# A change to a kernel

A Trainium2 kernel in Tile. Each change is traced through the code before it is run; then its result is given, and at the end why.

## The inputs

From the reference program:

~~~python
D_MODEL = 2048
BATCH = 1
SEQ = 256
DEPTH = 1
N_MEM = 256
RET_HEADS = 8
RET_QK_DIM = 128
RET_V_DIM = 256
D_RET_QK = RET_HEADS * RET_QK_DIM
D_RET_V = RET_HEADS * RET_V_DIM
RET_CHUNK = 128
RNN_WIDTH = D_MODEL
RNN_BLOCKS = 16
RNN_BLOCK = RNN_WIDTH // RNN_BLOCKS
RNN_CONV = 4
RG_C = 8.0
XA_HEADS = 4
XA_HEAD_DIM = D_MODEL // XA_HEADS
D_FF = 5632
FFN_CONV = 3
ROPE_BASE = 10000.0
NORM_EPS = 1e-6
GN_EPS = 1e-5
MAX_POS_OFFSET = 1024
kernel_name = "hybrid_retention_rglru_gated_merge"
~~~

The reference program's inputs, by name, type and shape:

~~~text
x: float32 [1, 256, 2048]
mem: float32 [1, 256, 2048]
positions: int32 [1, 256]
norm_mix_w: float32 [1, 2048]
w_in: float32 [1, 2048, 14336]
ret_gn_w: float32 [1, 2048]
rnn_conv_w: float32 [1, 4, 2048]
rnn_conv_b: float32 [1, 2048]
rg_w_a: float32 [1, 16, 128, 128]
rg_b_a: float32 [1, 2048]
rg_w_x: float32 [1, 16, 128, 128]
rg_b_x: float32 [1, 2048]
rg_lambda: float32 [1, 2048]
w_proj_ret: float32 [1, 2048, 2048]
w_proj_rnn: float32 [1, 2048, 2048]
w_mix_out: float32 [1, 2048, 2048]
norm_xa_w: float32 [1, 2048]
norm_mem_w: float32 [1, 2048]
xa_w_q: float32 [1, 2048, 2048]
xa_w_k: float32 [1, 2048, 2048]
xa_w_v: float32 [1, 2048, 2048]
xa_w_o: float32 [1, 2048, 2048]
norm_ffn_w: float32 [1, 2048]
ffn_w_up: float32 [1, 2048, 11264]
ffn_conv_w: float32 [1, 3, 11264]
ffn_conv_b: float32 [1, 11264]
ffn_w_down: float32 [1, 5632, 2048]
final_norm_w: float32 [2048]
~~~

## The kernel

This version passes the check below. Parts that the changes do not touch are left out, as marked.

~~~python
from contextlib import ExitStack
import numpy as np
import concourse.bass as bass
import concourse.tile as tile
from concourse import mybir
from concourse._compat import with_exitstack
F32 = mybir.dt.float32
F32R = mybir.dt.float32r
I32 = mybir.dt.int32
AF = mybir.ActivationFunctionType
ALU = mybir.AluOpType
AX = mybir.AxisListType
P = 128
D = 2048
S = 256
NT = D // P
HEADS = 8
DK = 128
DV = 256
XH = 4
XD = D // XH
FF = 5632
NF = FF // P
BW = 512
KC = 4
KH = 2
RAW_BUFS = 3
PART_BUFS = 3
AHEAD = 2
WARM = 8
URGENT = 5
EPS = 1e-6
GN_EPS = 1e-5
FF_PARTS = [4, 4, 3]
O_Q, O_K, O_V, O_G = 0, 1024, 2048, 4096
O_XR, O_YR, O_GA, O_GB = 6144, 8192, 10240, 12288
C_ID, C_INVF, C_SIGN, C_DEC = 0, 128, 129, 130
C_WIDTH = 130 + HEADS * S
def constants():
# ... lines 40 to 46 left out
    c[:, C_SIGN] = np.where(np.arange(P) < half, 1.0, -1.0)
    rel = np.arange(S, dtype=np.float64)[None, :] - np.arange(P, dtype=np.float64)[:, None]
    for h in range(HEADS):
        lg = np.log1p(-(2.0 ** (-5.0 - h)))
        dec = np.where(rel >= 0, np.exp(lg * np.maximum(rel, 0.0)), 0.0) * DK**-0.5
        c[:, C_DEC + h * S : C_DEC + (h + 1) * S] = dec
    return c
def weight_plan():
    w0 = "w_in"
    plan = []
    for g in range(2):
        for c in (O_Q, O_K):
            plan += [(w0, 0, NT, c + g * BW), (w0, 0, NT, O_V + g * 1024 + (c == O_K) * BW)]
        plan += [(w0, 0, NT, O_G + g * 1024 + b * BW) for b in range(2)]
    for b in range(4):
        plan += [(w0, 0, NT, c + b * BW) for c in (O_XR, O_YR)]
    for c, w in ((O_GB, "w_proj_rnn"), (O_GA, "w_proj_ret")):
        for b in range(4):
            plan += [(w0, 0, NT, c + b * BW), (w, 0, NT, b * BW)]
    plan += [("w_mix_out", 0, NT, b * BW) for b in range(4)]
    plan += [(w, 0, NT, b * BW) for b in range(4) for w in ("xa_w_k", "xa_w_q")]
    plan += [(w, 0, NT, b * BW) for w in ("xa_w_v", "xa_w_o") for b in range(4)]
    b0 = 0
    for nb_ in FF_PARTS:
        for b in range(b0, b0 + nb_):
            plan += [("ffn_w_up", 0, NT, c + b * BW) for c in (0, FF)]
        plan += [("ffn_w_down", b0 * BW, 4 * nb_, b * BW) for b in range(4)]
        b0 += nb_
    return plan
def weight_stream(inputs):
    out = []
    for name, row, nk, c in weight_plan():
        w = np.asarray(inputs[name])[0]
        for k in range(0, nk, KC):
            r = row + k * P
            out.append(w[r : r + KC * P, c : c + BW].reshape(KC, P, BW).transpose(1, 0, 2))
    return np.ascontiguousarray(np.stack(out))
@with_exitstack
def hybrid_layer(
    ctx: ExitStack,
    tc: tile.TileContext,
    x: bass.AP,
    mem: bass.AP,
    positions: bass.AP,
    rg_w_a: bass.AP,
    rg_w_x: bass.AP,
    final_norm_w: bass.AP,
    wall: bass.AP,
    consts: bass.AP,
    x_t: bass.AP,
# ... lines 97 to 99 left out
):
    nc = tc.nc
    act, dve, pe, pool, sp = nc.scalar, nc.vector, nc.tensor, nc.gpsimd, nc.sync
    cp = ctx.enter_context(tc.tile_pool(name="cp", bufs=1))
    wp = ctx.enter_context(tc.tile_pool(name="wp", bufs=2))
    bp = ctx.enter_context(tc.tile_pool(name="bp", bufs=27))
    tp = ctx.enter_context(tc.tile_pool(name="tp", bufs=10))
    sp_ = ctx.enter_context(tc.tile_pool(name="sp", bufs=2))
    pm = ctx.enter_context(tc.tile_pool(name="pm", bufs=3, space=bass.MemoryType.PSUM))
    px = ctx.enter_context(tc.tile_pool(name="px", bufs=2, space=bass.MemoryType.PSUM))
    count = [0]
    def nm(s):
        count[0] += 1
        return f"{s}_{count[0]}"
    def big(shape, dt=F32, s="b"):
        return bp.tile(shape, dt, tag="big", name=nm(s))
    def tmp(s="t"):
        return tp.tile([P, 2, S], F32, tag="tmp", name=nm(s))
    def acc():
        return pm.tile([P, 2, BW], F32, tag="acc", name=nm("acc"))
    def small(shape=(P, 2, S)):
        return px.tile(list(shape), F32, tag="sm", name=nm("sm"))
    def load_rows(src, c, cs=slice(0, BW), t=None):
        if t is None:
            t = big([P, 2, BW], s="nat")
        rows = src[0].rearrange("(t p) d -> p t d", p=P)
        sp.dma_start(out=t[:, :, cs], in_=rows[:, :, c * BW + cs.start : c * BW + cs.stop])
        return t
    NF2 = 2 * NF
    pa = cp.tile([P, P], F32, name="pa")
    pb = cp.tile([P, 80], F32, name="pb")
    pf = cp.tile([P, 4, NF2], F32, name="pf")
    act.dma_start(out=pa[:, 0:16], in_=by_feature[:, 0:16])
    cid = cp.tile([P, C_DEC], F32, name="cid")
# ... lines 134 to 136 left out
    ones = cp.tile([P, P], F32, name="ones")
    dve.memset(ones, 1.0)
    mhalf = cp.tile([P, 8], F32, name="mhalf")
    dve.memset(mhalf, -0.5)
    early = sp_.tile([P, 1], F32, tag="pt3", bufs=2, name="early")
    act.activation(early, ones[:, 0:1], AF.Identity, scale=ones[:, 1:2])
    warm = px.tile([P, 2, S], F32, tag="sm", name="warm")
    for _ in range(WARM):
        pe.matmul(warm[:, 0, 0:P], ones, ones, start=True, stop=True)
    plan = weight_plan()
    stream = [(row + k * P, c) for w, row, nk, c in plan for k in range(0, nk, KC)]
    assert len(stream) == wall.shape[0]
    ahead, taken, gemms = [], [0], [0]
    xin = []
    def load_x(n):
        while len(xin) < n:
            t = big([P, 2, BW], s="nat")
            rows = x[0].rearrange("(t p) d -> p t d", p=P)
            c = len(xin) * BW
            act.dma_start(out=t, in_=rows[:, :, c : c + BW])
            xin.append(t)
    def prefetch(n):
        while len(ahead) < n and taken[0] < len(stream):
            row, c = stream[taken[0]]
            src = wall[taken[0]]
            taken[0] += 1
            raw = wp.tile([P, KC, BW], F32, tag="raw", bufs=RAW_BUFS, name=nm("raw"))
            first = taken[0] == 1
            if taken[0] <= 4:
                xs.load(2 * taken[0] - 1)
            pieces = ((0, 1), (1, 2), (2, 4)) if first else ((0, 2), (2, 4)) if taken[0] <= 3 else ((0, 4),)
            for a, b in pieces:
                sp.dma_start(out=raw[:, a:b, :], in_=src[:, a:b, :])
                if first and a == 0:
                    sp.dma_start(out=xs.rest[0], in_=xs.rest[1])
                elif first and a == 1 or a == 0 and taken[0] <= 4:
                    xs.load(2 * taken[0])
            if taken[0] == 5:
                sp.dma_start(out=cid, in_=consts[:, 0:C_DEC])
                sp.dma_start(out=pa[:, 16:P], in_=by_feature[:, 16:P])
                sp.dma_start(out=pb, in_=by_feature[:, P : P + 80])
            if taken[0] == 7:
                sp.dma_start(out=pf.rearrange("p a n -> p (a n)"), in_=by_feature[:, P + 80 :])
            hi = wp.tile([P, KC, BW], F32R, tag="hi", bufs=PART_BUFS, name=nm("hi"))
            lo = wp.tile([P, KC, BW], F32R, tag="lo", bufs=PART_BUFS, name=nm("lo"))
            for a, b in pieces:
                if taken[0] <= 4:
                    xs[2 * (taken[0] - 1) + (b - 1) // KH]
                if first and b <= KH:
                    dve.tensor_copy(hi[:, a:b], raw[:, a:b])
                else:
                    act.copy(hi[:, a:b], raw[:, a:b])
                dve.tensor_tensor(
                    out=lo[:, a:b], in0=raw[:, a:b], in1=hi[:, a:b].bitcast(F32), op=ALU.subtract
                )
            parts = [(hi[:, k : k + KH], lo[:, k : k + KH]) for k in range(0, KC, KH)]
            ahead.append(((row, c), parts))
            if taken[0] >= 4:
                load_x(min(4, 2 * (taken[0] - 3)))
    pending, step = [], [0]
    def later(n, fn):
        pending.append((step[0] + n + 1, fn))
    def chunks(nk, w, row, c):
        w_, row_, nk_, c_ = plan[gemms[0]]
        assert (row_, nk_, c_) == (row, nk, c) and w_ == w, (gemms[0], row, nk, c)
        gemms[0] += 1
        for k in range(0, nk, KC):
            prefetch(1)
            (r_, c_), parts = ahead.pop(0)
            assert (r_, c_) == (row + k * P, c)
            prefetch(AHEAD)
            yield k, parts
            step[0] += 1
            due = [p for p in pending if p[0] <= step[0]]
            pending[:] = [p for p in pending if p[0] > step[0]]
            for _, fn in due:
                fn()
    def gemm_t(w, row, st, nk, col):
        accs = [acc(), acc()]
        first = gemms[0] == 0
        phase = 0
        for k0, parts in chunks(nk, w, row, col):
            last = k0 + KC >= nk
            tiles = [(kk, j) for j in range(2) for kk in range(KC)]
            if first and k0 == 0:
                runs = [[(t, pr, kk, j) for t in (0, 1)] for pr in range(2) for kk in range(KC) for j in range(2)]
            elif last:
                runs = [[(t, pr, kk, j) for kk, j in tiles] for pr in range(2) for t in (1 - pr, pr)]
            else:
                runs = [[(t, pr, kk, j) for pr in range(2) for kk, j in tiles] for t in (phase, 1 - phase)]
                phase = 1 - phase
            for i, run in enumerate(runs):
                for t, pr, kk, j in run:
                    k = k0 + kk
                    sx = st[k // 2][:, k % 2, :]
                    part = parts[kk // KH][t][:, kk % KH, (2 * pr + j) * P : (2 * pr + j + 1) * P]
                    a = accs[pr][:, j, :]
                    if t == 1:
                        a, sx = a[:, S:BW], sx[:, 0:S]
                    pe.matmul(
                        a, part, sx, start=k == 0 and t == 0, stop=k == nk - 1 and t == 0, skip_group_check=True
                    )
                if i + 1 == len(runs) // 2 and not last:
                    st[(k0 + KC) // 2 + 1]
        return accs
    def products_n(o, sx, hi, lo, tt, start, stop):
        h = sx[:, tt * P : (tt + 1) * P]
        l = sx[:, S + tt * P : S + (tt + 1) * P]
        pe.matmul(o, h, hi, start=start, stop=False)
        pe.matmul(o, l, hi, start=False, stop=False)
        pe.matmul(o, h, lo, start=False, stop=stop)
    def gemm_n(w, row, st, nk, col):
        a = acc()
        for k0, parts in chunks(nk, w, row, col):
            for tt in range(2):
                for kk in range(KC):
                    k = k0 + kk
                    hi, lo = (t[:, kk % KH, :] for t in parts[kk // KH])
                    products_n(a[:, tt, :], st[k // 2][:, k % 2, :], hi, lo, tt, k == 0, k == nk - 1)
        return a
    def product(o, l, r, start, stop):
        for i, (a, b) in enumerate(((l[0], r[0]), (l[0], r[1]), (l[1], r[0]))):
            pe.matmul(o, a, b, start=start and i == 0, stop=stop and i == 2, skip_group_check=True)
    def halves(t, j, cs=slice(0, S)):
        return t[:, j, cs], t[:, j, S + cs.start : S + cs.stop]
    def transposed(rows):
        for k in range(0, rows.shape[2], 2 * P):
            t = small()
            for j in range(2):
                for tt in range(2):
                    pe.transpose(
                        t[:, j, tt * P : (tt + 1) * P], rows[:, tt, k + j * P : k + (j + 1) * P], ident
                    )
            yield t
    def joined(a, s="j"):
        c = tmp("c")
        o = tmp(s)
        with tc.high_priority(URGENT):
            act.copy(c, a[:, :, S:BW])
            dve.tensor_tensor(out=o, in0=a[:, :, 0:S], in1=c, op=ALU.add)
        return o
    def split_pair(src, scale=None):
        t = big([P, 2, BW], F32R, s="s")
        if scale is None:
            act.copy(t[:, :, 0:S], src)
            dve.tensor_tensor(out=t[:, :, S:BW], in0=src, in1=t[:, :, 0:S].bitcast(F32), op=ALU.subtract)
        else:
            act.mul(t[:, :, 0:S], src, scale)
            dve.scalar_tensor_tensor(
                out=t[:, :, S:BW], in0=src, scalar=scale, in1=t[:, :, 0:S].bitcast(F32),
                op0=ALU.mult, op1=ALU.subtract,
            )
        return t
    def split_rows(a, r):
        hi, lo = (big([P, 2, BW], F32R, s="v") for _ in range(2))
        for tt in range(2):
            c = r[:, tt : tt + 1]
            act.mul(hi[:, tt, :], a[:, tt, :], c)
            dve.scalar_tensor_tensor(
                out=lo[:, tt, :], in0=a[:, tt, :], scalar=c, in1=hi[:, tt, :].bitcast(F32),
                op0=ALU.mult, op1=ALU.subtract,
            )
        return hi, lo
    def split_cols(src, wcol):
        t = big([P, 2, BW], F32R, s="s")
        for j in range(2):
            act.activation(t[:, j, 0:S], src[:, j, :], AF.Identity, scale=wcol(j))
            dve.scalar_tensor_tensor(
                out=t[:, j, S:BW], in0=src[:, j, :], scalar=wcol(j), in1=t[:, j, 0:S].bitcast(F32),
                op0=ALU.mult, op1=ALU.subtract,
            )
        return t
    half_rs0 = cp.tile([P, 2], F32, name="half_rs0")
    def col(t, base):
        return lambda i: t[:, base + i : base + i + 1]
    p_mix, p_cb = col(pa, 0), col(pa, 80)
    def p_cw(i, t):
        return pa[:, 16 + i * 16 + t : 17 + i * 16 + t]
    p_xa, p_mem, p_ffn = (col(pb, b) for b in (32, 48, 64))
    def spread_tokens(r):
        diag = tmp("diag")
        bc = small((P, S))
        for tt in range(2):
            dve.tensor_scalar_mul(diag[:, 0, tt * P : (tt + 1) * P], ident, r[:, tt : tt + 1])
            pe.matmul(
                bc[:, tt * P : (tt + 1) * P], ones, diag[:, 0, tt * P : (tt + 1) * P], start=True, stop=True
            )
        act.copy(rsb, bc)
    def rsqrt_small(ap, n, scale, eps):
        v = sp_.tile([P, n], F32, tag="rv", bufs=4, name=nm("rv"))
        dve.tensor_scalar(out=v, in0=ap, scalar1=scale, scalar2=eps, op0=ALU.mult, op1=ALU.add)
        o = sp_.tile([P, n], F32, tag="ro", bufs=5, name=nm("ro"))
        pool.tensor_tensor(out=o, in0=v, in1=mhalf[:, 0:n], op=ALU.pow)
        return o
    class Pairs(list):
        def __init__(self, src, wcol):
            self.src, self.wcol, self.raw = src, wcol, []
        def load(self, n):
            while len(self.raw) < n:
                k2 = len(self.raw)
                t = tmp("xt")
                src = self.src[:, 2 * k2 : 2 * k2 + 2, :]
                if k2 == 0 and self is xs:
                    sp.dma_start(out=t[:, 0, :], in_=src[:, 0, :])
                    self.rest = (t[:, 1, :], src[:, 1, :])
                else:
                    sp.dma_start(out=t, in_=src)
                self.raw.append(t)
        def __getitem__(self, i):
            while len(self) <= i:
                k2 = len(self)
                self.load(min(NT // 2, k2 + 2))
                self.append(split_cols(self.raw[k2], lambda j: self.wcol(2 * k2 + j)))
            return list.__getitem__(self, i)
    xs = Pairs(x_t, p_mix)
    qjoin = [joined(t, "q") for t in gemm_t("w_in", 0, xs, NT, O_Q)]
    posi = big([P, S], I32, s="posi")
    sp.dma_start(out=posi, in_=positions[0].partition_broadcast(P))
    def rms(rows, pin=False):
        ss = sp_.tile([P, 2, 4], F32, tag="ss0", name=nm("ss"))
        for c in range(4):
            for tt in range(2):
                junk = tp.tile([P, BW], F32, tag="tmp", name=nm("junk"))
                i = act.activation(junk, rows[c][:, tt, :], AF.Square, accum_out=ss[:, tt, c : c + 1])
                if pin:
                    tc.keep_in_program_order(i)
        var = sp_.tile([P, 2], F32, tag="var", name=nm("var"))
        dve.tensor_reduce(out=var, in_=ss, axis=AX.X, op=ALU.add)
        return rsqrt_small(var, 2, 1.0 / D, EPS)
    rs0 = rms(xin, pin=True)
    dve.tensor_scalar_mul(half_rs0, rs0, 0.5)
    rsb = cp.tile([P, S], F32, name="rsb")
    rsb2 = rsb[:, None, :].to_broadcast([P, 2, S])
    def scaled(a, s):
        z = joined(a, s)
        dve.tensor_tensor(out=z, in0=z, in1=rsb2, op=ALU.mult)
        return z
    half_gn = pb[:, 16:32]
    dve.tensor_scalar_mul(half_gn, half_gn, 0.5)
    cos = cp.tile([P, S], F32, name="cos")
    sin = cp.tile([P, S], F32, name="sin")
    TWO_PI = 2.0 * np.pi
# ... lines 379 to 381 left out
    MAGIC = 12582912.0
# ... lines 383 to 403 left out
        for pr in range(2):
# ... lines 405 to 415 left out
    ret = []
    def finish_head(g, hh, raw):
        for t in transposed(raw):
            ret.append(split_cols(t, lambda j: half_gn[:, g * 8 + hh * 2 + j : g * 8 + hh * 2 + j + 1]))
    def retain(g, qr, kr, vs, dec, gates):
        stats = sp_.tile([P, 8, 2], F32, tag="mv", name=nm("mv"))
        raws = []
        def scores(hh):
# ... lines 424 to 428 left out
            pr_ = tp.tile([P, 384], F32, tag="pret", bufs=2, name=nm("pret"))
            dve.tensor_tensor(out=pr_[:, 0:S], in0=sc[:, 0:S], in1=dec[:, hh, :], op=ALU.mult)
            dve.tensor_tensor(out=pr_[:, S:384], in0=sc[:, S:384], in1=dec[:, hh, 0:P], op=ALU.mult)
            phi, plo = (tp.tile([P, 384], F32R, tag="tmp", name=nm("ps")) for _ in range(2))
# ... lines 433 to 435 left out
        def values(hh, phi, plo):
# ... lines 437 to 443 left out
            bn = sp_.tile([P, 2, 6], F32, tag="bn", name=nm("bn"))
# ... lines 445 to 495 left out
    def sm16(s):
        return cp.tile([P, 16], F32, name=s)
# ... lines 498 to 500 left out
    act.activation(l_z, l_abs, AF.Exp, scale=-1.0)
# ... lines 502 to 518 left out
    rnn = []
    def recur(b, rgw, xr, gl):
        aa, tt_, ti = big([P, 4, S], s="aa"), big([P, 4, S], s="tt"), big([P, 4, S], s="ti")
        for j in range(4):
            t = 4 * b + j
            c1 = slice(t, t + 1)
            gp = small()
            for i in range(2):
                pe.matmul(gp[:, i, :], rgw[:, i, j, :], xr[:, j, :], start=True, stop=True)
            tr = tp.tile([P, S], F32, tag="tr", bufs=2, name=nm("tr"))
            act.activation(tr, gp[:, 0, :], AF.Tanh, scale=0.5, bias=half_ba[:, c1])
            act.activation(ti[:, j, :], gp[:, 1, :], AF.Tanh, scale=0.5, bias=half_bx[:, c1])
            act.activation(aa[:, j, :], tr, AF.Exp, scale=neg_half_c[:, c1], bias=neg_half_c[:, c1])
            act.activation(tt_[:, j, :], tr, AF.Tanh, scale=half_c[:, c1], bias=half_c[:, c1])
        for pr in range(2):
            cs = slice(2 * pr, 2 * pr + 2)
            a2 = tmp("a2")
            dve.tensor_tensor(out=a2, in0=aa[:, cs, :], in1=aa[:, cs, :], op=ALU.mult)
            dve.scalar_tensor_tensor(
                out=tt_[:, cs, :], in0=a2, scalar=1.0, in1=tt_[:, cs, :], op0=ALU.add, op1=ALU.mult
            )
        act.activation(tt_, tt_, AF.Sqrt, scale=0.25)
        dve.scalar_tensor_tensor(out=ti, in0=ti, scalar=1.0, in1=xr, op0=ALU.add, op1=ALU.mult)
        dve.tensor_tensor(out=ti, in0=ti, in1=tt_, op=ALU.mult)
        for j in range(4):
            dve.tensor_tensor_scan(
                out=xr[:, j, :], data0=aa[:, j, :], data1=ti[:, j, :], initial=0.0, op0=ALU.mult, op1=ALU.add
            )
        for pr in range(2):
            o = tmp("rn")
            cs = slice(2 * pr, 2 * pr + 2)
            dve.tensor_tensor(out=o, in0=xr[:, cs, :], in1=gl[:, cs, :], op=ALU.mult)
            rnn.append(split_pair(o, 0.5))
    for b in range(4):
        rgw = big([P, 2, 4, P], s="rgw")
        for i, src in enumerate((rg_w_a, rg_w_x)):
            sp.dma_start(out=rgw[:, i], in_=src[0, 4 * b : 4 * b + 4].rearrange("g i j -> i g j"))
        xr = big([P, 4, S], s="xr")
        for pr, a in enumerate(gemm_t("w_in", 0, xs, NT, O_XR + b * BW)):
            z = scaled(a, "xz")
            for j in range(2):
                t = 4 * b + 2 * pr + j
                y = xr[:, 2 * pr + j, :]
                act.activation(y, z[:, j, :], AF.Identity, scale=p_cw(3, t), bias=p_cb(t))
                for s in range(1, 4):
                    dve.scalar_tensor_tensor(
# ... lines 565 to 567 left out
        gl = big([P, 4, S], s="gl")
        for pr, a in enumerate(gemm_t("w_in", 0, xs, NT, O_YR + b * BW)):
            y = scaled(a, "yz")
            y2, th = tmp("y2"), tmp("yt")
            act.activation(y2, y, AF.Square)
            dve.tensor_scalar(out=y2, in0=y2, scalar1=0.044715 * K0, scalar2=K0, op0=ALU.mult, op1=ALU.add)
            dve.tensor_tensor(out=y2, in0=y2, in1=y, op=ALU.mult)
            act.activation(th, y2, AF.Tanh)
            dve.scalar_tensor_tensor(
                out=gl[:, 2 * pr : 2 * pr + 2, :], in0=th, scalar=1.0, in1=y, op0=ALU.add, op1=ALU.mult
            )
        later(0, lambda a=(b, rgw, xr, gl): recur(*a))
    def gated(c0, w, st, b, o):
        a = gemm_n("w_in", 0, xs, NT, c0 + b * BW)
        t = tp.tile([P, 2, BW], F32, tag="sig", bufs=2, name=nm("sig"))
        for tt in range(2):
            act.activation(t[:, tt, :], a[:, tt, :], AF.Tanh, scale=half_rs0[:, tt : tt + 1])
        z = gemm_n(w, 0, st, NT, b * BW)
        dve.scalar_tensor_tensor(out=o, in0=t, scalar=1.0, in1=z, op0=ALU.add, op1=ALU.mult)
        return o
    merged = []
    def turn_merged(m, pr):
        for t in transposed(m[:, :, pr * S : (pr + 1) * S]):
            merged.append(split_pair(t, 0.5))
    mb = [gated(O_GB, "w_proj_rnn", rnn, b, big([P, 2, BW], s="mb")) for b in range(4)]
    for b in range(4):
        m = gated(O_GA, "w_proj_ret", ret, b, big([P, 2, BW], s="m"))
        dve.tensor_add(m, m, mb[b])
        for pr in range(2):
            later(pr, lambda m=m, pr=pr: turn_merged(m, pr))
    hrow = [load_rows(x, c) for c in range(4)]
    mnat = [load_rows(mem, c) for c in range(4)]
    ms = Pairs(mem_t, p_mem)
    def residual(w, st, out, wcol, steps=None):
        ss = sp_.tile([P, 2, 4], F32, tag="ss0", name=nm("ss"))
        for b in range(4):
            if steps:
                steps(b)
            h = hrow[b]
            dve.tensor_add(h, h, gemm_n(w, 0, st, NT, b * BW))
            squares(h, ss, b)
            for pr in range(2):
                later(pr, lambda b=b, pr=pr: turn(b, pr, out, wcol))
        return ss
    def turn(b, pr, out, wcol):
        for t in transposed(hrow[b][:, :, pr * S : (pr + 1) * S]):
            out.append(split_cols(t, lambda j: wcol(4 * b + 2 * pr + j)))
    def squares(y, ss, i):
        for tt in range(2):
            square(y[:, tt, :], ss[:, tt, i : i + 1])
    def square(y, o):
        junk = tp.tile([P, BW], F32, tag="tmp", name=nm("junk"))
        act.activation(junk[:, 0 : y.shape[1]], y, AF.Square, accum_out=o)
    def rstd_rows(ss):
        var = sp_.tile([P, 2], F32, tag="var", name=nm("var"))
        dve.tensor_reduce(out=var, in_=ss, axis=AX.X, op=ALU.add)
        return rsqrt_small(var, 2, 1.0 / D, EPS)
    rsms = []
    def memory_steps(b):
        if b == 1:
            rsms.append(rms(mnat))
            later(3, lambda: spread_tokens(rsms[0]))
        if b == 3:
            ms.load(2)
            later(0, lambda: ms[0])
            later(1, lambda: ms[1])
    h1s = []
    ss1 = residual("w_mix_out", merged, h1s, p_xa, memory_steps)
    lscale = sp_.tile([P, 2], F32, tag="ls", name="lscale")
    dve.tensor_scalar_mul(lscale, rstd_rows(ss1), float(XD**-0.5))
    pTs, done = [], [0]
    def softmax(q, k):
        lg = small()
        for tt in range(2):
            for i in range(4):
                product(
                    lg[:, tt, :], halves(q[i // 2], i % 2, slice(tt * P, (tt + 1) * P)),
                    halves(k[i // 2], i % 2), i == 0, i == 3,
                )
        mx, nb, sm, rsm = (sp_.tile([P, 2], F32, tag=f"sx{i}", name=nm("sx")) for i in range(4))
        dve.tensor_reduce(out=mx, in_=lg, axis=AX.X, op=ALU.max)
        dve.scalar_tensor_tensor(out=nb, in0=mx, scalar=-1.0, in1=lscale, op0=ALU.mult, op1=ALU.mult)
        pr_ = tmp("prob")
        for tt in range(2):
            c1 = slice(tt, tt + 1)
            act.activation(
                pr_[:, tt, :], lg[:, tt, :], AF.Exp, scale=lscale[:, c1], bias=nb[:, c1], accum_out=sm[:, c1]
            )
        dve.reciprocal(rsm, sm)
        for tt in range(2):
            dve.tensor_scalar_mul(pr_[:, tt, :], pr_[:, tt, :], rsm[:, tt : tt + 1])
        later(1, lambda: transpose_probs(pr_))
    def transpose_probs(pr_):
        t = small()
        for kt in range(2):
            for tt in range(2):
                pe.transpose(t[:, kt, tt * P : (tt + 1) * P], pr_[:, tt, kt * P : (kt + 1) * P], ident)
        if done[0] == len(pTs):
            two = tp.tile([P, 2, BW], F32, tag="sig", bufs=2, name=nm("pT"))
            pTs.extend(two[:, i, :].rearrange("p (k s) -> p k s", s=S) for i in range(2))
        pT = pTs[done[0]]
        done[0] += 1
        act.copy(pT, t)
    for b in range(XH):
        ks = []
        for a in gemm_t("xa_w_k", 0, ms, NT, b * BW):
            z = joined(a, "kz")
            dve.tensor_tensor(out=z, in0=z, in1=rsb2, op=ALU.mult)
            ks.append(split_pair(z))
        qs = [split_pair(joined(a, "qz")) for a in gemm_t("xa_w_q", 0, h1s, NT, b * BW)]
        later(0, lambda a=(qs, ks): softmax(*a))
    osp = []
    def attend(b, v):
        phi, plo = (tp.tile([P, 2, S], F32R, tag="tmp", name=nm("ps")) for _ in range(2))
        act.copy(phi, pTs[b])
        dve.tensor_tensor(out=plo, in0=pTs[b], in1=phi.bitcast(F32), op=ALU.subtract)
        for pr in range(2):
            o = small()
            for j in range(2):
                cs = slice((2 * pr + j) * P, (2 * pr + j + 1) * P)
                for kt in range(2):
                    product(
                        o[:, j, :], [t[:, kt, cs] for t in v], (phi[:, kt, :], plo[:, kt, :]), kt == 0, kt == 1
                    )
            oc = tmp("oc")
            act.copy(oc, o)
            osp.append(split_pair(oc))
    for b in range(XH):
        v = split_rows(gemm_n("xa_w_v", 0, ms, NT, b * BW), rsms[0])
        later(0, lambda b=b, v=v: attend(b, v))
    h2s = []
    ss2 = residual("xa_w_o", osp, h2s, p_ffn)
    rs2 = rstd_rows(ss2)
    later(1, lambda: spread_tokens(rs2))
    def conv_up(c0, b, dst):
        for pr, a in enumerate(gemm_t("ffn_w_up", 0, h2s, NT, c0 + b * BW)):
            z = scaled(a, "uz")
            for j in range(2):
                t = c0 // P + 4 * b + 2 * pr + j
                y = dst[:, 2 * pr + j, :]
                act.activation(y, z[:, j, :], AF.Identity, scale=pf[:, 2, t : t + 1], bias=pf[:, 3, t : t + 1])
                for s in range(1, 3):
                    dve.scalar_tensor_tensor(
                        out=y[:, s:S], in0=z[:, j, 0 : S - s], scalar=pf[:, 2 - s, t : t + 1], in1=y[:, s:S],
                        op0=ALU.mult, op1=ALU.add,
                    )
    def down(b0, hid, b, final):
        n = len(hid) * 2
        h = hrow[b]
        if not final or b < 3:
            a = gemm_n("ffn_w_down", b0 * BW, hid, n, b * BW)
            dve.tensor_add(h, h, a)
            if final:
                finish(b)
            return
        accs = [acc(), acc()]
        parts = [p for _, ps in chunks(n, "ffn_w_down", b0 * BW, b * BW) for p in ps]
        for tt in range(2):
            for c in range(2):
                cs = slice(c * S, (c + 1) * S)
                for k in range(n):
                    hi, lo = (t[:, k % KH, cs] for t in parts[k // KH])
                    products_n(accs[c][:, tt, 0:S], hid[k // 2][:, k % 2, :], hi, lo, tt, k == 0, k == n - 1)
                y = h[:, tt, cs]
                dve.tensor_add(y, y, accs[c][:, tt, 0:S])
                junk = tp.tile([P, S], F32, tag="tr", bufs=2, name=nm("junk"))
                dve.scalar_tensor_tensor(
                    out=junk, in0=y, scalar=1.0, in1=y, op0=ALU.mult, op1=ALU.mult,
                    accum_out=ss3[:, tt, b + c : b + c + 1],
                )
            part = sp_.tile([P, 1], F32, tag="pt3", bufs=2, name=nm("pt3"))
            dve.tensor_reduce(out=part, in_=ss3[:, tt, 0:4], axis=AX.X, op=ALU.add)
            dve.tensor_scalar(out=part, in0=part, scalar1=1.0 / D, scalar2=EPS, op0=ALU.mult, op1=ALU.add)
            r = rsqrt_small(ss3[:, tt, 4:5], 1, 1.0 / D, part)
            for c in (1, 0, 3, 2):
                y = hrow[c][:, tt, :]
                if c == 3:
                    dve.scalar_tensor_tensor(
                        out=y, in0=y, scalar=r, in1=wfin[1][:, 1, :], op0=ALU.mult, op1=ALU.mult
                    )
                elif c == 1:
                    dve.tensor_scalar_mul(y, y, r)
                else:
                    act.mul(y, y, r)
                queue = act if c == 2 else sp
                queue.dma_start(out=out[0, tt * P : (tt + 1) * P, c * BW : (c + 1) * BW], in_=y)
    ss3 = sp_.tile([P, 2, 5], F32, tag="ss3", bufs=1, name="ss3")
    def finish(b):
        for tt in range(2):
            y = hrow[b][:, tt, :]
            square(y, ss3[:, tt, b : b + 1])
            dve.tensor_tensor(out=y, in0=y, in1=wfin[b // 2][:, b % 2, :], op=ALU.mult)
    b0 = 0
    for part, nb_ in enumerate(FF_PARTS):
        final = part == len(FF_PARTS) - 1
        hid = []
        for b in range(b0, b0 + nb_):
            gt, vl = big([P, 4, S], s="fg"), big([P, 4, S], s="fv")
            conv_up(0, b, gt)
            conv_up(FF, b, vl)
            for pr in range(2):
                cs = slice(2 * pr, 2 * pr + 2)
                th, o = tmp("ft"), tmp("fo")
                act.activation(th, gt[:, cs, :], AF.Tanh, scale=0.5)
                dve.scalar_tensor_tensor(out=o, in0=th, scalar=1.0, in1=gt[:, cs, :], op0=ALU.add, op1=ALU.mult)
                dve.tensor_tensor(out=o, in0=o, in1=vl[:, cs, :], op=ALU.mult)
                hid.append(split_pair(o, 0.5))
        if final:
            wfin = []
            for i in range(2):
                t = big([P, 2, BW], s="wf")
                sp.dma_start(
                    out=t.rearrange("p a n -> p (a n)"),
                    in_=final_norm_w[i * 1024 : (i + 1) * 1024].partition_broadcast(P),
                )
                wfin.append(t)
        for b in range(4):
            down(b0, hid, b, final)
        b0 += nb_
_INS = [
    "x", "mem", "positions", "rg_w_a", "rg_w_x", "final_norm_w",
]
_BY_FEATURE = [
# ... lines 791 to 793 left out
def kernel(**inputs):
    import concourse.bacc as bacc
    from concourse.bass_utils import run_bass_kernel_spmd
    nc = bacc.Bacc("TRN2", target_bir_lowering=False, num_devices=1, dynamic_dma_scratch_size=1024)
    arrays, args = {}, []
    given = {name: np.ascontiguousarray(inputs[name]) for name in _INS}
# ... lines 800 to 806 left out
    for name, a in given.items():
        arrays[f"in_{name}"] = a
        args.append(
            nc.dram_tensor(f"in_{name}", a.shape, mybir.dt.from_np(a.dtype), kind="ExternalInput").ap()
        )
    args.append(nc.dram_tensor("out_0", (1, S, D), F32, kind="ExternalOutput").ap())
# ... lines 813 to 817 left out
~~~

## The check

Each version is built for the chip and then run in the instruction-level simulator with its race detector on. The run must end, and the outputs must be finite and agree with the reference within bounds. A version can fail by a data race, a semaphore race, a deadlock, NaN or inf, wrong values, a read of memory that it has not written, or a refusal by the build. The simulator fills memory that was never written with NaN and refuses most reads of bytes that still belong to an earlier tile. Tile gives a tile its slot at its first write; tiles of one tag take their slots in the order in which the code first writes them, while other ready work may be reordered; a deadlock over slots is found when the kernel is built. The race detector takes semaphore waits and drains, with what follows from them, as order. Queue order serves between TensorE's matmuls and transposes, except in the row-tile case below; on another engine it does not order a compute instruction's write after an earlier compute instruction's read, whatever the distance. It also counts as data races, when nothing orders them, two engines on one PSUM bank and 32-partition quadrant, reads included; two matmuls from different row tiles of one tiling mode into one bank and quadrant; and two Pool instructions in which different Q7 cores both read or both write the same 16 partitions, the cores being counted from each operand's start partition. A wait on an engine's compute instruction covers its earlier compute instructions. Most reads of SBUF or PSUM bytes last written under another tensor's name are refused, padding included.

## Change 1, to the kernel above

~~~diff
--- before.py
+++ after.py
@@ -63,23 +63,61 @@
     for c, w in ((O_GB, "w_proj_rnn"), (O_GA, "w_proj_ret")):
         for b in range(4):
             plan += [(w0, 0, NT, c + b * BW), (w, 0, NT, b * BW)]
-    plan += [("w_mix_out", 0, NT, b * BW) for b in range(4)]
+    plan += residual_plan("w_mix_out")
     plan += [(w, 0, NT, b * BW) for b in range(4) for w in ("xa_w_k", "xa_w_q")]
-    plan += [(w, 0, NT, b * BW) for w in ("xa_w_v", "xa_w_o") for b in range(4)]
+    plan += [("xa_w_v", 0, NT, b * BW) for b in range(4)]
+    plan += residual_plan("xa_w_o")
     b0 = 0
     for nb_ in FF_PARTS:
         for b in range(b0, b0 + nb_):
             plan += [("ffn_w_up", 0, NT, c + b * BW) for c in (0, FF)]
-        plan += [("ffn_w_down", b0 * BW, 4 * nb_, b * BW) for b in range(4)]
+        if nb_ == 4:
+            plan += [("ffn_w_down", b0 * BW, NT, b * BW, (b + 1) * BW) for b in (0, 2)]
+        else:
+            plan += [("ffn_w_down", b0 * BW, 4 * nb_, b * BW) for b in range(4)]
         b0 += nb_
     return plan
+def residual_plan(w):
+    return [(w, 0, NT, 0, BW)] + [(w, 0, NT, b * BW) for b in (2, 3)]
+PAIR_UNITS = [
+    ("p", None, (1, 8)),
+    ("q1", "A", ("new", 0, 0)),
+    ("p", None, (1, 12)),
+    ("q3", "B", ("new", 1, 1)),
+    ("q5", "A", ("add", 0, 1)),
+    ("p", None, (0, 8)),
+    ("q6", "A", ("sum",)),
+    ("p", None, (0, 12)),
+    ("q7", "B", ("add", 0, 1)),
+    ("q2", None, ("new", 1, 0)),
+    ("q4", "A", ("add", 1, 0)),
+]
+def entry_units(e):
+    w, row, nk, cols = e[0], e[1], e[2], e[3:]
+    if len(cols) == 1:
+        return [("p", None, "new", (w, tuple(row + (k + i) * P for i in range(KC)), cols[0])) for k in range(0, nk, KC)]
+    out = []
+    for kind, slot, a in PAIR_UNITS:
+        if kind == "p":
+            out.append((kind, slot, "new", (w, tuple(row + (a[1] + i) * P for i in range(KC)), cols[a[0]])))
+        elif a[0] == "sum":
+            out.append((kind, slot, "sum", None))
+        else:
+            out.append((kind, slot, a[0], (w, tuple(row + (2 * i + a[1]) * P for i in range(KC)), cols[a[2]])))
+    return out
+def weight_units():
+    units, index = [], {}
+    for e in weight_plan():
+        for kind, slot, op, piece in entry_units(e):
+            if piece is not None:
+                index.setdefault(piece, len(index))
+            units.append((kind, slot, op, index.get(piece)))
+    return units, list(index)
 def weight_stream(inputs):
     out = []
-    for name, row, nk, c in weight_plan():
+    for name, rows, c in weight_units()[1]:
         w = np.asarray(inputs[name])[0]
-        for k in range(0, nk, KC):
-            r = row + k * P
-            out.append(w[r : r + KC * P, c : c + BW].reshape(KC, P, BW).transpose(1, 0, 2))
+        out.append(np.stack([w[r : r + P, c : c + BW] for r in rows], axis=1))
     return np.ascontiguousarray(np.stack(out))
 @with_exitstack
 def hybrid_layer(
@@ -102,7 +140,7 @@
     act, dve, pe, pool, sp = nc.scalar, nc.vector, nc.tensor, nc.gpsimd, nc.sync
     cp = ctx.enter_context(tc.tile_pool(name="cp", bufs=1))
     wp = ctx.enter_context(tc.tile_pool(name="wp", bufs=2))
-    bp = ctx.enter_context(tc.tile_pool(name="bp", bufs=27))
+    bp = ctx.enter_context(tc.tile_pool(name="bp", bufs=25))
     tp = ctx.enter_context(tc.tile_pool(name="tp", bufs=10))
     sp_ = ctx.enter_context(tc.tile_pool(name="sp", bufs=2))
     pm = ctx.enter_context(tc.tile_pool(name="pm", bufs=3, space=bass.MemoryType.PSUM))
@@ -144,8 +182,9 @@
     for _ in range(WARM):
         pe.matmul(warm[:, 0, 0:P], ones, ones, start=True, stop=True)
     plan = weight_plan()
-    stream = [(row + k * P, c) for w, row, nk, c in plan for k in range(0, nk, KC)]
-    assert len(stream) == wall.shape[0]
+    stream, pieces_ = weight_units()
+    assert len(pieces_) == wall.shape[0]
+    held = {}
     ahead, taken, gemms = [], [0], [0]
     xin = []
     def load_x(n):
@@ -157,16 +196,28 @@
             xin.append(t)
     def prefetch(n):
         while len(ahead) < n and taken[0] < len(stream):
-            row, c = stream[taken[0]]
-            src = wall[taken[0]]
+            kind, slot, op, i = stream[taken[0]]
+            src = None if i is None else wall[i]
             taken[0] += 1
-            raw = wp.tile([P, KC, BW], F32, tag="raw", bufs=RAW_BUFS, name=nm("raw"))
             first = taken[0] == 1
+            if op == "new":
+                raw = wp.tile(
+                    [P, KC, BW], F32, tag="held" if slot else "raw", bufs=2 if slot else RAW_BUFS, name=nm("raw")
+                )
+                if slot:
+                    held[slot] = raw
+            else:
+                raw = held[slot]
             if taken[0] <= 4:
                 xs.load(2 * taken[0] - 1)
             pieces = ((0, 1), (1, 2), (2, 4)) if first else ((0, 2), (2, 4)) if taken[0] <= 3 else ((0, 4),)
             for a, b in pieces:
-                sp.dma_start(out=raw[:, a:b, :], in_=src[:, a:b, :])
+                if op == "new":
+                    sp.dma_start(out=raw[:, a:b, :], in_=src[:, a:b, :])
+                elif op == "add":
+                    pool.dma_start(out=raw, in_=src, accum_op=ALU.add)
+                else:
+                    dve.tensor_tensor(out=raw, in0=raw, in1=held["B"], op=ALU.add)
                 if first and a == 0:
                     sp.dma_start(out=xs.rest[0], in_=xs.rest[1])
                 elif first and a == 1 or a == 0 and taken[0] <= 4:
@@ -190,27 +241,28 @@
                     out=lo[:, a:b], in0=raw[:, a:b], in1=hi[:, a:b].bitcast(F32), op=ALU.subtract
                 )
             parts = [(hi[:, k : k + KH], lo[:, k : k + KH]) for k in range(0, KC, KH)]
-            ahead.append(((row, c), parts))
+            ahead.append((kind, parts))
             if taken[0] >= 4:
                 load_x(min(4, 2 * (taken[0] - 3)))
     pending, step = [], [0]
     def later(n, fn):
         pending.append((step[0] + n + 1, fn))
-    def chunks(nk, w, row, c):
-        w_, row_, nk_, c_ = plan[gemms[0]]
-        assert (row_, nk_, c_) == (row, nk, c) and w_ == w, (gemms[0], row, nk, c)
+    def units(*e):
+        assert plan[gemms[0]] == e, (gemms[0], plan[gemms[0]], e)
         gemms[0] += 1
-        for k in range(0, nk, KC):
+        for _ in entry_units(e):
             prefetch(1)
-            (r_, c_), parts = ahead.pop(0)
-            assert (r_, c_) == (row + k * P, c)
+            kind, parts = ahead.pop(0)
             prefetch(AHEAD)
-            yield k, parts
+            yield kind, parts
             step[0] += 1
             due = [p for p in pending if p[0] <= step[0]]
             pending[:] = [p for p in pending if p[0] > step[0]]
             for _, fn in due:
                 fn()
+    def chunks(nk, w, row, c):
+        for i, (kind, parts) in enumerate(units(w, row, nk, c)):
+            yield i * KC, parts
     def gemm_t(w, row, st, nk, col):
         accs = [acc(), acc()]
         first = gemms[0] == 0
@@ -254,6 +306,71 @@
                     hi, lo = (t[:, kk % KH, :] for t in parts[kk // KH])
                     products_n(a[:, tt, :], st[k // 2][:, k % 2, :], hi, lo, tt, k == 0, k == nk - 1)
         return a
+    def pair_add(w, row, st, ss, c0, c1, h0, h1):
+        xz, yv, rw = acc(), acc(), acc()
+        x, z, y, v, r, u = (t[:, i, :] for t in (xz, yv, rw) for i in range(2))
+        where = {
+            "q1": (x, "a", 0, 0), "q2": (y, "a", 1, 0), "q3": (r, "s", 3, 0), "q4": (x, "a", 1, 1),
+            "q5": (z, "s", 0, 0), "q6": (x, "s", 1, 0), "q7": (x, "s", 2, 0),
+        }
+        begun, plain = set(), 0
+        def run(o, key, ops, parts):
+            for kk, (h, l) in enumerate(ops):
+                hi, lo = (t[:, kk % KH, :] for t in parts[kk // KH])
+                pe.matmul(o, h, hi, start=key not in begun, stop=False, skip_group_check=True)
+                begun.add(key)
+                pe.matmul(o, l, hi, start=False, stop=False, skip_group_check=True)
+                pe.matmul(o, h, lo, start=False, stop=kk == KC - 1, skip_group_check=True)
+        def add(o, i, op=ALU.add):
+            dve.tensor_tensor(out=o, in0=o, in1=i, op=op)
+        for kind, parts in units(w, row, NT, c0, c1):
+            if kind == "p":
+                k0, (a, b), (ka, kb) = ((8, (r, u), "ru"), (12, (r, u), "ru"), (8, (y, v), "yv"), (12, (y, v), "yv"))[plain]
+                plain += 1
+                for tt, (o, key) in enumerate(((a, ka), (b, kb))):
+                    cs = slice(tt * P, (tt + 1) * P)
+                    run(o, key, [halves(st[(k0 + k) // 2], k % 2, cs) for k in range(KC)], parts)
+            else:
+                o, t, j, tt = where[kind]
+                if t == "a":
+                    ops = [halves(st[k], j, slice(tt * P, (tt + 1) * P)) for k in range(KC)]
+                else:
+                    ops = [(ss[k][:, 0, j * P : (j + 1) * P], ss[k][:, 1, j * P : (j + 1) * P]) for k in range(KC)]
+                key = {"q1": "x", "q4": "x", "q6": "x", "q7": "x", "q2": "y", "q3": "r", "q5": "z"}[kind]
+                run(o, key, ops, parts)
+            if kind == "q1":
+                add(h0[:, 0, :], x)
+            elif kind == "q3":
+                add(h1, rw)
+            elif kind == "q5":
+                add(h1, z[:, None, :].to_broadcast([P, 2, BW]))
+            elif kind == "q6":
+                add(h1[:, 0, :], x, ALU.subtract)
+            elif kind == "q7":
+                add(h1[:, 1, :], x, ALU.subtract)
+            elif kind == "q2":
+                add(h0, yv)
+            elif kind == "q4":
+                add(h0[:, 1, :], x)
+    def sums(src, scale=None):
+        t = big([P, 2, BW], F32R, s="ss")
+        m = tmp("sm")
+        f = m.rearrange("p a n -> p (a n)")
+        s1, s2, s3, s4 = (f[:, i * P : (i + 1) * P] for i in range(4))
+        a11, a21, a12, a22 = (src[:, j, i * P : (i + 1) * P] for j in range(2) for i in range(2))
+        dve.tensor_tensor(out=s1, in0=a21, in1=a22, op=ALU.subtract)
+        dve.tensor_tensor(out=s2, in0=s1, in1=a11, op=ALU.subtract)
+        dve.tensor_tensor(out=s3, in0=a11, in1=a21, op=ALU.subtract)
+        dve.tensor_tensor(out=s4, in0=a12, in1=s2, op=ALU.add)
+        if scale is None:
+            act.copy(t[:, 0, :], f)
+            dve.tensor_tensor(out=t[:, 1, :], in0=f, in1=t[:, 0, :].bitcast(F32), op=ALU.subtract)
+        else:
+            act.mul(t[:, 0, :], f, scale)
+            dve.scalar_tensor_tensor(
+                out=t[:, 1, :], in0=f, scalar=scale, in1=t[:, 0, :].bitcast(F32), op0=ALU.mult, op1=ALU.subtract
+            )
+        return t
     def product(o, l, r, start, stop):
         for i, (a, b) in enumerate(((l[0], r[0]), (l[0], r[1]), (l[1], r[0]))):
             pe.matmul(o, a, b, start=start and i == 0, stop=stop and i == 2, skip_group_check=True)
@@ -355,9 +472,10 @@
     def rms(rows, pin=False):
         ss = sp_.tile([P, 2, 4], F32, tag="ss0", name=nm("ss"))
         for c in range(4):
+            r = rows[c] if rows else load_rows(mem, c)
             for tt in range(2):
                 junk = tp.tile([P, BW], F32, tag="tmp", name=nm("junk"))
-                i = act.activation(junk, rows[c][:, tt, :], AF.Square, accum_out=ss[:, tt, c : c + 1])
+                i = act.activation(junk, r[:, tt, :], AF.Square, accum_out=ss[:, tt, c : c + 1])
                 if pin:
                     tc.keep_in_program_order(i)
         var = sp_.tile([P, 2], F32, tag="var", name=nm("var"))
@@ -579,16 +697,22 @@
         later(0, lambda a=(b, rgw, xr, gl): recur(*a))
     def gated(c0, w, st, b, o):
         a = gemm_n("w_in", 0, xs, NT, c0 + b * BW)
-        t = tp.tile([P, 2, BW], F32, tag="sig", bufs=2, name=nm("sig"))
+        t = big([P, 2, BW], s="sig")
         for tt in range(2):
             act.activation(t[:, tt, :], a[:, tt, :], AF.Tanh, scale=half_rs0[:, tt : tt + 1])
         z = gemm_n(w, 0, st, NT, b * BW)
         dve.scalar_tensor_tensor(out=o, in0=t, scalar=1.0, in1=z, op0=ALU.add, op1=ALU.mult)
         return o
-    merged = []
+    merged, merged_sums = [], []
     def turn_merged(m, pr):
         for t in transposed(m[:, :, pr * S : (pr + 1) * S]):
-            merged.append(split_pair(t, 0.5))
+            if len(merged) < KC:
+                c = tmp("mt")
+                act.mul(c, t, 0.5)
+                merged.append(split_pair(c))
+                merged_sums.append(sums(c))
+            else:
+                merged.append(split_pair(t, 0.5))
     mb = [gated(O_GB, "w_proj_rnn", rnn, b, big([P, 2, BW], s="mb")) for b in range(4)]
     for b in range(4):
         m = gated(O_GA, "w_proj_ret", ret, b, big([P, 2, BW], s="m"))
@@ -596,18 +720,21 @@
         for pr in range(2):
             later(pr, lambda m=m, pr=pr: turn_merged(m, pr))
     hrow = [load_rows(x, c) for c in range(4)]
-    mnat = [load_rows(mem, c) for c in range(4)]
     ms = Pairs(mem_t, p_mem)
-    def residual(w, st, out, wcol, steps=None):
+    def residual(w, st, ssum, out, wcol, steps=None):
         ss = sp_.tile([P, 2, 4], F32, tag="ss0", name=nm("ss"))
-        for b in range(4):
+        for bs in ((0, 1), (2,), (3,)):
             if steps:
-                steps(b)
-            h = hrow[b]
-            dve.tensor_add(h, h, gemm_n(w, 0, st, NT, b * BW))
-            squares(h, ss, b)
-            for pr in range(2):
-                later(pr, lambda b=b, pr=pr: turn(b, pr, out, wcol))
+                steps(bs[0])
+            if len(bs) > 1:
+                pair_add(w, 0, st, ssum, 0, BW, hrow[0], hrow[1])
+            else:
+                h = hrow[bs[0]]
+                dve.tensor_add(h, h, gemm_n(w, 0, st, NT, bs[0] * BW))
+            for i, b in enumerate(bs):
+                squares(hrow[b], ss, b)
+                for pr in range(2):
+                    later(2 * i + pr, lambda b=b, pr=pr: turn(b, pr, out, wcol))
         return ss
     def turn(b, pr, out, wcol):
         for t in transposed(hrow[b][:, :, pr * S : (pr + 1) * S]):
@@ -624,15 +751,15 @@
         return rsqrt_small(var, 2, 1.0 / D, EPS)
     rsms = []
     def memory_steps(b):
-        if b == 1:
-            rsms.append(rms(mnat))
-            later(3, lambda: spread_tokens(rsms[0]))
+        if b == 0:
+            rsms.append(rms(None))
+            later(7, lambda: spread_tokens(rsms[0]))
         if b == 3:
             ms.load(2)
             later(0, lambda: ms[0])
             later(1, lambda: ms[1])
     h1s = []
-    ss1 = residual("w_mix_out", merged, h1s, p_xa, memory_steps)
+    ss1 = residual("w_mix_out", merged, merged_sums, h1s, p_xa, memory_steps)
     lscale = sp_.tile([P, 2], F32, tag="ls", name="lscale")
     dve.tensor_scalar_mul(lscale, rstd_rows(ss1), float(XD**-0.5))
     pTs, done = [], [0]
@@ -663,7 +790,7 @@
             for tt in range(2):
                 pe.transpose(t[:, kt, tt * P : (tt + 1) * P], pr_[:, tt, kt * P : (kt + 1) * P], ident)
         if done[0] == len(pTs):
-            two = tp.tile([P, 2, BW], F32, tag="sig", bufs=2, name=nm("pT"))
+            two = big([P, 2, BW], s="pT")
             pTs.extend(two[:, i, :].rearrange("p (k s) -> p k s", s=S) for i in range(2))
         pT = pTs[done[0]]
         done[0] += 1
@@ -676,7 +803,7 @@
             ks.append(split_pair(z))
         qs = [split_pair(joined(a, "qz")) for a in gemm_t("xa_w_q", 0, h1s, NT, b * BW)]
         later(0, lambda a=(qs, ks): softmax(*a))
-    osp = []
+    osp, osp_sums = [], []
     def attend(b, v):
         phi, plo = (tp.tile([P, 2, S], F32R, tag="tmp", name=nm("ps")) for _ in range(2))
         act.copy(phi, pTs[b])
@@ -692,11 +819,13 @@
             oc = tmp("oc")
             act.copy(oc, o)
             osp.append(split_pair(oc))
+            if len(osp_sums) < KC:
+                osp_sums.append(sums(oc))
     for b in range(XH):
         v = split_rows(gemm_n("xa_w_v", 0, ms, NT, b * BW), rsms[0])
         later(0, lambda b=b, v=v: attend(b, v))
     h2s = []
-    ss2 = residual("xa_w_o", osp, h2s, p_ffn)
+    ss2 = residual("xa_w_o", osp, osp_sums, h2s, p_ffn)
     rs2 = rstd_rows(ss2)
     later(1, lambda: spread_tokens(rs2))
     def conv_up(c0, b, dst):
@@ -760,7 +889,7 @@
     b0 = 0
     for part, nb_ in enumerate(FF_PARTS):
         final = part == len(FF_PARTS) - 1
-        hid = []
+        hid, hid_sums = [], []
         for b in range(b0, b0 + nb_):
             gt, vl = big([P, 4, S], s="fg"), big([P, 4, S], s="fv")
             conv_up(0, b, gt)
@@ -772,6 +901,8 @@
                 dve.scalar_tensor_tensor(out=o, in0=th, scalar=1.0, in1=gt[:, cs, :], op0=ALU.add, op1=ALU.mult)
                 dve.tensor_tensor(out=o, in0=o, in1=vl[:, cs, :], op=ALU.mult)
                 hid.append(split_pair(o, 0.5))
+                if nb_ == 4 and len(hid_sums) < KC:
+                    hid_sums.append(sums(o, 0.5))
         if final:
             wfin = []
             for i in range(2):
@@ -781,8 +912,12 @@
                     in_=final_norm_w[i * 1024 : (i + 1) * 1024].partition_broadcast(P),
                 )
                 wfin.append(t)
-        for b in range(4):
-            down(b0, hid, b, final)
+        if nb_ == 4:
+            for b in (0, 2):
+                pair_add("ffn_w_down", b0 * BW, hid, hid_sums, b * BW, (b + 1) * BW, hrow[b], hrow[b + 1])
+        else:
+            for b in range(4):
+                down(b0, hid, b, final)
         b0 += nb_
 _INS = [
     "x", "mem", "positions", "rg_w_a", "rg_w_x", "final_norm_w",
~~~

### Trace

1. Hunks, in order.
- Plan: pair entries for w_mix_out, xa_w_o and the two 4-block ffn_w_down parts; `PAIR_UNITS`, `weight_units`, and a deduplicated wall.
- `bp` goes from bufs=27 to bufs=25 (tag "big").
- `prefetch`: new tag "held", bufs 2, 8 KiB each; ops new/add/sum, with add as a Pool accumulating DMA.
- `units` and `chunks`.
- `pair_add`: three acc tiles (6 banks). `sums`: one big, one tmp.
- `rms(None)` loads mem rows one at a time.
- `gated`: its `t` moves from tag "sig" to tag "big". `turn_merged` adds sums.
- `residual`: blocks (0,1),(2,),(3,). Memory steps are moved.
- pT moves to big; osp sums and hid sums are added; `down` is replaced where nb_ == 4.

2. Space. "held" adds 2 x 8192 = 16384 B. "big" drops 2 x 4096 = 8192 B, and "sig" vanishes, 2 x 4096 = 8192 B. The net is 0 B, so SBUF size is unchanged.

3. Is the algebra right? A(tt,j) is token half tt and k parity j; B(j,c) likewise. Slot A holds B11, then B11+B12, then +B22 ("sum"), then +B21. Slot B holds B22, then B22+B12.
- `s1`=a21-a22, `s2`=s1-a11, `s3`=a11-a21, `s4`=a12+s2.
- h1 half 0: s4·B22 + s1(B11+B12) - a11·B11 - s2(B11+B12+B22) = a11·B12 + a12·B22.
- h1 half 1: s1(B11+B12) minus x after q7 = a21·B12 + a22·B22, since s2+s3 = -a22.
- h0 half 1: x after q4 = a21·B11 + a22·B21. h0 half 0: a11·B11 + a12·B21.
- The plain units add k=8..15 for both columns. Values close.

4. PSUM flags in `pair_add`. Keys x,z,y,v,r,u are six distinct banks, and `start=key not in begun` is true once per bank. x starts at q1; q6, q7 and q4 add. The Trainium skill's PSUM page allows a synchronised read of a partial sum in mid-group. `add` has one PSUM input, the other being hrow in SBUF. `"ru"` unpacks to keys "r","u". Legal.

5. Are the operands present? Unit 0 reads merged[4],[5], made by b=2. `turn_merged` for b=3 fires after units 0 and 1. Unit 2 (k0=12) reads merged[6],[7]: present. osp: attend(3) fires after unit 0, also in time. The delayed turns 2*i+pr land at steps 1..4 of block 2's four units, in index order. Closed.

6. Weights. The q5 and q7 piece is the same (parity 0, col 1), stored once, and `wall[i]` agrees with the deduplicated list. Shape [P,KC,BW] matches. Add units come after taken[0]=4, so pieces is ((0,4),) and each add runs once. The accumulate goes through Pool, which the Trainium skill's DMA page requires. Tile sees raw written again after its readers. The scratch setting of 1024 is not changed, and 128 rows of 8 KiB give about 9 write descriptors per engine. No fault is seen.

7. "held": A, B, then the next A'. A' is written after q4, B is last read at q7, so some slot frees. No cycle.

8. Now "big" with 25 slots. Who is live at `mb = [gated(O_GB, "w_proj_rnn", rnn, b, ...)]`, b=0? xs: 16 k-tiles in pairs, 8 tiles, read again by every later `gemm_n("w_in", 0, xs...)`. ret: 8 heads x 256 features, one `split_cols` each, 8 tiles, read later by w_proj_ret. rnn: two per recur, 8 tiles, read by b=0..3. Sum 24.

9. Trip b=0. `t = big([P, 2, BW], s="sig")` is first written by Tanh: 25. Then `dve.scalar_tensor_tensor(out=o, in0=t, ...)` writes mb[0] while reading t, so o needs a 26th slot while t is still held. t is released only after this instruction; rnn only after b=3's matmuls; xs and ret after the GA loop. Does the old code agree with the count? There 24 + mb[0..2] = 27, and mb[3] is written after rnn's last read frees its slots: exactly the old 27. The count is confirmed.

10. Can reordering free something? b=1's t is later in the tag's first-write order than mb[0], so it cannot get a slot either. To release ret or xs, all four GA gemms must finish; their acc slots (3) are drained only through t tiles that come later in the order. rnn's release needs b=1..3, drained the same way. Nothing frees. Even without sig in "big", mb[1] would be the 26th.

11. Is it met earlier? In `recur` for b=3: xs 8, ret 8, rnn 6, then xr, gl, ti, aa, tt = 27. rgw can be dropped, since gp of j=2,3 can run once gp of j=0,1 have been read by their Tanh, which needs only ti and two tr. That fits 27 exactly. With 25: 22 + rgw, xr, gl = 25, and ti, the first of the three to be written, needs a slot. It finds none: gp of j=0,1 fill the two "sm" slots and wait for ti's Tanh, so j=3's matmul never reads rgw. xr and gl are read at the end of recur. The cycle is met here, before gated. Whether recur(2) already blocks (rgw of b=3 is traced before it) makes no difference to the kind.

12. Remaining places. `rms(None)`: each mem tile is written by `load_rows` before its Square; fine. spread_tokens at step +8 rewrites rsb after the rnn readers and before ks; Tile orders it. The pT tiles in big are written before attend reads them. These raise no separate fault.

13. Weighing: algebra, PSUM flags, operand timing and the accumulating DMA all close. The "big" pool does not: 27 live tiles in `recur` and at least 26 in `gated` against 25 slots, with every release behind the blocked write on any schedule. The bytes fit, so this is not a lack of space but a cycle of slot waits, expected when the kernel is built. The forecast is a deadlock.

Verdict before the run: it deadlocks (chance of passing: 4 in 100).

### Result

The version deadlocked.

~~~text
DeadlockException: Deadlock detected!
Tile raw_1231_9006 (needed by I-9007, InstDMACopy from kernel.py::216) is waiting for a slot of tag 'held' of pool 'wp' (bufs=2); all of that tag's slots are held by raw_823_6105, raw_855_6218.
Tile tr_516_3656 (needed by I-3657, InstActivation from kernel.py::647) is waiting for a slot of tag 'tr' of pool 'tp' (bufs=2); all of that tag's slots are held by tr_512_3640, tr_514_3648.
Tile tt_509_3635 (needed by I-3644, InstActivation from kernel.py::650) is waiting for a slot of tag 'big' of pool 'bp' (bufs=25); all of that tag's slots are held by aa_508_3634, gl_478_3411, rgw_501_3590, s_10_121, s_15_135, s_17_144, s_219_1535, s_221_1545, s_226_1585, s_228_1595, s_22_158, s_24_167, s_29_212, s_30_217, s_363_2651, s_365_2661, s_370_2709, s_372_2719, s_402_2842, s_404_2847, s_462_3263, s_464_3268, s_8_110, ti_510_3636, xr_442_3172.
Tile hi_545_3875 (needed by I-3877, InstTensorCopy from kernel.py::239) is waiting for a slot of tag 'hi' of pool 'wp' (bufs=3); all of that tag's slots are held by hi_529_3732, hi_532_3770, hi_542_3837.
Tile acc_540_3834 (needed by I-3849, InstMatmult from kernel.py::288) is waiting for a slot of tag 'acc' of pool 'pm' (bufs=3); all of that tag's slots are held by acc_503_3594, acc_504_3595, acc_539_3833.
Tile raw_563_4013 (needed by I-4014, InstDMACopy from kernel.py::216) is waiting for a slot of tag 'raw' of pool 'wp' (bufs=3); all of that tag's slots are held by raw_544_3873, raw_547_3911, raw_550_3949.
If the tiles on a line above must be live at the same time, raise bufs= for their tag or give some of them another tag.
  line 948, in kernel: with tile.TileContext(nc) as tc:
~~~

## Trying a fix

Step 11 found it. The blocked tile is `tt_509` of recur(2), not `ti`: 20 `s_` tiles (xs 8, ret 8, rnn 4), `rgw_501` of b=3, `xr_442`, `gl_478`, `aa_508` and `ti_510` fill the 25 slots of "big" from `bufs=25`. Steps 8 to 10 give the same shortage in `gated`.

~~~diff
--- before.py
+++ after.py
@@ -637,5 +637,7 @@
     rnn = []
     def recur(b, rgw, xr, gl):
-        aa, tt_, ti = big([P, 4, S], s="aa"), big([P, 4, S], s="tt"), big([P, 4, S], s="ti")
+        at = wp.tile([P, 2, 4, S], F32, tag="held", bufs=2, name=nm("at"))
+        ti = wp.tile([P, 4, S], F32, tag="held", bufs=2, name=nm("ti"))
+        aa, tt_ = at[:, 0], at[:, 1]
         for j in range(4):
             t = 4 * b + j
@@ -698,9 +700,8 @@
     def gated(c0, w, st, b, o):
         a = gemm_n("w_in", 0, xs, NT, c0 + b * BW)
-        t = big([P, 2, BW], s="sig")
         for tt in range(2):
-            act.activation(t[:, tt, :], a[:, tt, :], AF.Tanh, scale=half_rs0[:, tt : tt + 1])
+            act.activation(o[:, tt, :], a[:, tt, :], AF.Tanh, scale=half_rs0[:, tt : tt + 1])
         z = gemm_n(w, 0, st, NT, b * BW)
-        dve.scalar_tensor_tensor(out=o, in0=t, scalar=1.0, in1=z, op0=ALU.add, op1=ALU.mult)
+        dve.scalar_tensor_tensor(out=o, in0=o, scalar=1.0, in1=z, op0=ALU.add, op1=ALU.mult)
         return o
     merged, merged_sums = [], []
@@ -714,10 +715,11 @@
             else:
                 merged.append(split_pair(t, 0.5))
-    mb = [gated(O_GB, "w_proj_rnn", rnn, b, big([P, 2, BW], s="mb")) for b in range(4)]
+    mbs = [wp.tile([P, 2, 2, BW], F32, tag="held", bufs=2, name=nm("mb")) for _ in range(2)]
+    mb = [gated(O_GB, "w_proj_rnn", rnn, b, mbs[b // 2][:, b % 2]) for b in range(4)]
     for b in range(4):
         m = gated(O_GA, "w_proj_ret", ret, b, big([P, 2, BW], s="m"))
         dve.tensor_add(m, m, mb[b])
         for pr in range(2):
-            later(pr, lambda m=m, pr=pr: turn_merged(m, pr))
+            later(pr + 4 * (b == 2), lambda m=m, pr=pr: turn_merged(m, pr))
     hrow = [load_rows(x, c) for c in range(4)]
     ms = Pairs(mem_t, p_mem)
~~~

The "held" slots stand idle until `w_mix_out`, so they can carry the scratch of `recur`, then `mb`. "big" then peaks at 25 in recur(3), 24 in the GB loop and 25 in the GA loop, where b=2's turns now wait for xs to be released. No bytes are added. The risks are these exact fits, later counts that also touch 25, and a hidden fault in the pair units or the accumulating DMA, which have not yet run. Chance of passing: 72 in 100.

The patched version passed the check.

The run confirms that the patched order builds and passes the check; it was not run on a chip. The patch cures the fault and keeps the pair scheme. It gives up the separate `t` in `gated`, the chance for the scratch of two `recur` calls to overlap freely, and the early turn of b=2. No run tested the delayed `later(pr + 4 * (b == 2), ...)` alone, so its need is not proven.

## Why change 1 failed

By the check's text, Tile gives a tile its slot at its first write, in code order within a tag, and a deadlock over slots is found when the kernel is built. Here `xs`, `ret` and `rnn` wait for later gemms, and `xr`, `gl`, `aa` and `ti` for steps that need `tt_`. Before the change, `bufs=27` covered the 26 tiles of `recur(2)` and the 27 of b=3 once its rgw was given back.

On a chip. The build stops while the instructions are being ordered, so no program exists and nothing reaches a chip.

The trace in hindsight. The forecast of a deadlock was right. Step 11 decided it, with the inventory of `xs` and `ret` in step 8. Step 11 is false in its place: "The cycle is met here" is said of b=3 with `ti` finding no slot, while the block came in `recur(2)`, where `ti` already had one. The step left that call open, though its count was within reach.

The shortage in `gated` was not reached in the failing build. The patched version does not have it, since `mb` lies in "held" and Tanh writes straight into `o`. Its passing run supports steps 3 to 7, on the algebra, the PSUM flags, the operands, the accumulating DMA and "held", within the simulator.

To carry over. When a change lowers `bufs` of a shared tag or puts more tiles under it, list the tiles live at each point, including the next iteration's tile that is first written before a deferred body. Leave out the tiles that can be released before the blocked write, and compare each total with the new count.
